# A change to a kernel

A Trainium2 kernel in Tile for eight cores. Each change is traced through the code before it is run; then its result is given, and at the end why.

## The inputs

From the reference program:

~~~python
D_MODEL = 1024
BATCH = 1
SEQ = 1024
DEPTH = 1
DEC_BATCH = 1
DEC_SEQ = 256
PAST_LEN = 128
D_MIX = D_MODEL
HEAD_DIM = 64
D_ATTN = D_MIX // 2
N_HEADS = D_ATTN // HEAD_DIM
N_KV_HEADS = 2
Q_PER_KV = N_HEADS // N_KV_HEADS
D_KV = N_KV_HEADS * HEAD_DIM
D_CONV = D_MIX - D_ATTN
CONV_WIDTH = 31
CONV_PAD = CONV_WIDTH // 2
D_IN = D_ATTN + 2 * D_KV + 2 * D_CONV
N_EXPERTS = 16
CAPACITY_FACTOR = 2
D_EXPERT = D_MODEL
GRID_W = 64
ROPE_THETA = 10000.0
ROPE_AXIS_DIM = HEAD_DIM // 2
Q_BLOCK = 128
EPS = 1e-6
kernel_name = "hybrid_conformer_axialgqa_ec_moe_encoder"
_drawn_inputs = setup_float32
def setup_float32(seed: int = 0) -> dict:
    key = jax.random.key(0)
    ks = jax.random.split(key, 24)
    f32 = jnp.float32
    nrm = lambda k, shape, sc: jax.random.normal(k, shape, f32) * sc
    D = D_MODEL
    return {
        "x_prompt": nrm(ks[0], (BATCH, SEQ, D), 1.0),
        "x_sample": nrm(ks[1], (DEC_BATCH, DEC_SEQ, D), 1.0),
        "c_prompt": nrm(ks[2], (BATCH, D), 1.0),
        "c_sample": nrm(ks[3], (DEC_BATCH, D), 1.0),
        "ada_w": nrm(ks[4], (DEPTH, D, 6 * D), 0.5 * D ** -0.5),
        "ada_b": nrm(ks[5], (DEPTH, 6 * D), 0.02),
        "norm_mix": 1.0 + nrm(ks[6], (DEPTH, D), 0.05),
        "w_in": nrm(ks[7], (DEPTH, D, D_IN), D ** -0.5),
        "q_norm": 1.0 + nrm(ks[8], (DEPTH, HEAD_DIM), 0.05),
        "k_norm": 1.0 + nrm(ks[9], (DEPTH, HEAD_DIM), 0.05),
        "conv_w": nrm(ks[10], (DEPTH, CONV_WIDTH, 1, D_CONV), CONV_WIDTH ** -0.5),
        "conv_b": nrm(ks[11], (DEPTH, D_CONV), 0.02),
        "conv_ln_g": 1.0 + nrm(ks[12], (DEPTH, D_CONV), 0.05),
        "conv_ln_b": nrm(ks[13], (DEPTH, D_CONV), 0.02),
        "w_out": nrm(ks[14], (DEPTH, D_MIX, D), D_MIX ** -0.5),
        "norm_ffn": 1.0 + nrm(ks[15], (DEPTH, D), 0.05),
        "w_router": nrm(ks[16], (DEPTH, D, N_EXPERTS), D ** -0.5),
        "w_gate": nrm(ks[17], (DEPTH, N_EXPERTS, D, D_EXPERT), D ** -0.5),
        "w_up": nrm(ks[18], (DEPTH, N_EXPERTS, D, D_EXPERT), D ** -0.5),
        "w_down": nrm(ks[19], (DEPTH, N_EXPERTS, D_EXPERT, D), D_EXPERT ** -0.5),
    }
def setup_float32(seed=0):
    import zlib
    import numpy as np
    out = dict(_drawn_inputs(seed))
    spreads = {}
    factors = {'ada_b': 3.94,
     'norm_mix': 6.786,
     'q_norm': 8.0,
     'k_norm': 8.0,
     'conv_b': 8.0,
     'conv_ln_g': 7.046,
     'conv_ln_b': 8.0,
     'norm_ffn': 5.212}
    for name, (base, spread) in spreads.items():
        noise = np.random.default_rng([zlib.crc32(name.encode()), seed]).standard_normal(out[name].shape)
        drawn = base * np.exp(spread * noise) if base else spread * noise
        out[name] = __import__('jax').numpy.asarray(drawn.astype(out[name].dtype))
    for name, factor in factors.items():
        out[name] = (out[name] * factor).astype(out[name].dtype)
    return out
def setup_inputs():
    return {k: jnp.asarray(v).astype(jnp.bfloat16) for k, v in setup_float32(0).items()}
~~~

## The kernel

This version passes the check below. Parts that the changes do not touch are left out, as marked.

~~~python
import numpy as np
from concourse import mybir
import concourse.bass as bass
C8 = ("core_a", "core_b", "hbm")
BF, F32, F16, F32R, I32 = (mybir.dt.bfloat16, mybir.dt.float32, mybir.dt.float16,
                           mybir.dt.float32r, mybir.dt.int32)
A = mybir.AluOpType
AF = mybir.ActivationFunctionType
X = mybir.AxisListType.X
G8 = [list(range(8))]
def input_shard_spec():
    return {
        "x_prompt": (None, C8, None),
        "x_sample": (None, C8, None),
        "c_prompt": (None, C8),
        "c_sample": (None, C8),
        "ada_w": (None, C8, None),
        "conv_w": (None, None, None, C8),
        "conv_b": (None, C8),
        "w_gate": (None, C8, None, None),
        "w_up": (None, C8, None, None),
        "w_down": (None, C8, None, None),
# ... lines 23 to 36 left out
def kernel(tc, ins, outs):
    nc = tc.nc
    V, S, T, P, SY = nc.vector, nc.scalar, nc.tensor, nc.gpsimd, nc.sync
# ... lines 40 to 55 left out
    SYNC = mybir.DependencyInfo(mybir.DependencyClass.Sync, mybir.DependencyReason.DATA)
    def bc(ap, shape):
        return ap.broadcast_to(shape)
    def after(inst, on):
        tc.add_manual_dep(inst.ins, on.ins.name, SYNC, reason="stage the loads")
        return inst
    def exchange(*moves):
        with tc.collective(replica_groups=G8, shared_outs=[m[0] for m in moves], sems=len(moves)) as cc:
            incs = [cc.remote_dma_broadcast_einops(o, i, remote_sem=s_, **{kind: pat})
                    for (o, i, kind, pat), s_ in zip(moves, cc.sems)]
            for (o, i, kind, pat), s_, n in zip(moves, cc.sems, incs):
                cc.wait_inc(s_, n, acquire=[o])
    A2A, AG = ("rearrange", "R p S f -> S p R f"), ("repeat", "R p f -> S p R f")
    with tc.sbuf_pool(name="wts", bufs=1) as wp, tc.sbuf_pool(name="per", bufs=1) as pp, \
            tc.tile_pool(name="dr", bufs=1, space=bass.MemoryType.DRAM) as dp:
        wo = wp.tile([128, 8, 1024], BF, name="wo")
        wg = [wp.tile([128, 8, 1024], BF, name="wg0"), None]
        wu = [wp.tile([128, 8, 1024], BF, name="wu0"), None]
        wd = [None, None]
        xo = pp.tile([128, 1024], BF, name="xo")
        xos = pp.tile([128, 256], BF, name="xos")
        md = pp.tile([128, 32, 2], F32, name="md")
        cst = pp.tile([128, 448], F32, name="cst")
        identf = pp.tile([128, 128], F32, name="identf")
        identh = pp.tile([128, 128], F16, name="identh")
        identb = pp.tile([128, 128], BF, name="identb")
        rcol = pp.tile([128, 74], F32, name="rcol")
        wr = pp.tile([128, 8, 16], BF, name="wr")
        idxb = pp.tile([128, 2], F32, name="idxb")
        tokc = pp.tile([128, 8], F32, name="tokc")
        rows_p = [pp.tile([128, 1024], F16, name=f"rowp{i}") for i in range(4)]
        rows_s = [pp.tile([128, 256], F16, name=f"rows{i}") for i in range(3)]
        mixT = pp.tile([128, 8, 160], F16, name="mixT")
        iota_s = pp.tile([128, 128], F16, name="iota_s")
        iota_a = pp.tile([128, 128], F16, name="iota_a")
        iota_t = pp.tile([128, 1024], F16, name="iota_t")
        eps = pp.tile([128, 1], F32, name="eps")
        def rsqrt(dst, tmp, src, scale):
            S.activation(tmp, src, AF.Ln, scale=scale, bias=eps[0:dst.shape[0]])
            return S.activation(dst, tmp, AF.Exp, scale=-0.5)
        def wload(wt, src, c0, c1):
            return [SY.dma_start(out=wt[:, c:c + 2], in_=src.rearrange("(k p) f -> p k f", p=128)[:, c:c + 2])
                    for c in range(c0, c1, 2)]
        with tc.sbuf_pool(name="ph1", bufs=1) as q1:
            with tc.psum_pool(name="ps1", bufs=1) as psp:
                def b1(nm, dt=F32, n=512):
                    return psp.tile([128, n], dt, name=nm, tag="b1", bufs=8)
                S.preload_act_table_set("natural_log_exp_and_others")
                zz = pp.tile([128, 512], BF, name="zz")
                V.memset(zz[:], 0.0)
                V.memset(eps[:], 1e-6)
                dif = q1.tile([128, 128], F32, name="dif")
                P.iota(dif[:], pattern=[[1, 128]], base=0, channel_multiplier=-1, allow_small_or_imprecise_dtypes=True)
                V.tensor_scalar(identf[:], dif[:], 0.0, None, op0=A.is_equal)
                V.tensor_copy(identb[:], identf[:])
                idi = V.tensor_copy(identh[:], identf[:])
                P.iota(iota_s[:], pattern=[[1, 128]], base=0, channel_multiplier=0, allow_small_or_imprecise_dtypes=True)
                P.iota(iota_a[:], pattern=[[-2, 128]], base=1023, channel_multiplier=0, allow_small_or_imprecise_dtypes=True)
                P.iota(iota_t[:], pattern=[[1, 1024]], base=0, channel_multiplier=0, allow_small_or_imprecise_dtypes=True)
                P.iota(tokc[:], pattern=[[128, 8]], base=0, channel_multiplier=1, allow_small_or_imprecise_dtypes=True)
                def warm(pw_, n, dep=None, w=512):
                    for i in range(n):
                        m = T.matmul(pw_[:, 0:w], lhsT=zz[:, 0:128], rhs=zz[:, 0:w], start=True, stop=True)
                        if dep is not None and i == 0:
                            after(m, dep)
                warm(b1("pw0"), 12)
                rc = q1.tile([128, 2], BF, name="rc")
                SY.dma_start(out=rc[:, 0:1], in_=ins["c_prompt"].rearrange("b p -> p b"))
                S.dma_start(out=rc[:, 1:2], in_=ins["c_sample"].rearrange("b p -> p b"))
                ada1 = q1.tile([128, 2048], BF, name="ada1")
                SY.dma_start(out=ada1[:], in_=ins["ada_w"][0][:, 0:2048])
                xs = q1.tile([32, 1024], BF, name="xs")
                SY.dma_start(out=xo[:], in_=ins["x_prompt"][0])
                SY.dma_start(out=xs[:], in_=ins["x_sample"][0])
                rows = q1.tile([74, 128], BF, name="rows")
                for a, n, nm in ((0, 8, "norm_mix"), (8, 8, "norm_ffn"), (16, 48, "ada_b"), (64, 4, "conv_ln_g"), (68, 4, "conv_ln_b")):
                    SY.dma_start(out=rows[a:a + n], in_=ins[nm][0].rearrange("(k p) -> k p", p=128))
                for i, nm in enumerate(("q_norm", "k_norm")):
                    SY.dma_start(out=rows[72 + i:73 + i].rearrange("p (h f) -> p h f", h=2),
                                 in_=bc(ins[nm][0:1, :].unsqueeze(1), [1, 2, 64]))
                SY.dma_start(out=cst[:], in_=const_d[:, :])
                rope = q1.tile([128, 2, 160], F32, name="rope")
                SY.dma_start(out=rope[:], in_=rope_d[bass.ds(pid, 1), :, :, :].rearrange("o p a b -> p (o a) b"))
                wrow = q1.tile([31, 64], BF, name="wrow")
                SY.dma_start(out=wrow[:], in_=ins["conv_w"][0].rearrange("w o c -> w (o c)"))
                cbr = q1.tile([1, 64], BF, name="cbr")
# ... lines 142 to 145 left out
                wk = q1.tile([128, 8, 256], BF, name="wk")
                wq = q1.tile([128, 8, 512], BF, name="wq")
                wgt = q1.tile([128, 8, 512], BF, name="wgt")
                wvl = q1.tile([128, 8, 512], BF, name="wvl")
                ada2 = wg[0][:, 0:4].rearrange("p a f -> p (a f)")
                cf = q1.tile([128, 2], F32, name="cf")
                cl = q1.tile([128, 2], F32, name="cl")
                sc = q1.tile([128, 2], F16, name="sc")
                with tc.issue_after(idi.ins):
                    V.tensor_scalar(cl[:], rc[:], -80.0, None, op0=A.max)
                S.activation(cf[:], cl[:], AF.Exp, scale=-1.0)
# ... lines 157 to 160 left out
                for j in range(16):
                    T.matmul(pm[:, 2 * j:2 * j + 2], lhsT=ada1[:, 128 * j:128 * j + 128], rhs=sc[:], start=True, stop=True)
                modp = q1.tile([128, 32], F32, name="modp")
                modi = V.tensor_copy(modp[:], pm[:, 0:32])
                mall = q1.tile([128, 8, 32], F32, name="mall")
                exchange((mall[:], modp[:], *AG))
                after(SY.dma_start(out=wk[:], in_=wv[:, :, 512:768]), modi)
                for c in range(0, 8, 4):
# ... lines 169 to 175 left out
                ssq = q1.tile([128, 2], F32, name="ssq")
                V.memset(ssq[:], 1.0)
                rst = q1.tile([128, 2], F32, name="rst")
                lnt = q1.tile([128, 2], F32, name="lnt")
                xn = q1.tile([128, 1024], F32, name="xn")
                xns = q1.tile([32, 1024], F32, name="xns")
# ... lines 182 to 192 left out
                def pxv(k):
                    return px[k // 2][:, 160 * (k % 2):160 * (k % 2) + 160]
# ... lines 195 to 197 left out
                g2m = q1.tile([128, 128], F32R, name="g2m")
                hsr = q1.tile([128, 128], F32R, name="hsr")
# ... lines 200 to 202 left out
                md1 = q1.tile([128, 16, 2], F32, name="md1")
                gs = q1.tile([128, 8, 2], F32, name="gs")
# ... lines 205 to 207 left out
                h32 = q1.tile([128, 8, 160], F32, name="h32", tag="h32", bufs=1)
                hh = q1.tile([128, 8, 160], F16, name="hh")
                hl = q1.tile([128, 8, 160], F16, name="hl")
# ... lines 211 to 225 left out
                def proj(dst, w, c0, part=2):
                    for k in range(8):
                        T.matmul(dst, lhsT=w[:, k, c0:c0 + 128], rhs=(hl if part == 1 else hh)[:, k],
                                 start=(k == 0 and part != 1), stop=(k == 7 and part != 0))
                sqk = q1.tile([64, 8, 2, 160], F32R, name="sqk")
                sva = q1.tile([64, 8, 2, 160], F16, name="sva")
                RVA = q1.tile([64, 8, 2, 160], F16, name="RVA")
                RQ = q1.tile([128, 8, 2, 160], F32R, name="RQ")
                RQS = q1.tile([128, 2, 256], F32R, name="RQS")
# ... lines 235 to 238 left out
                A2 = q1.tile([128, 1056 + 288], F16, name="A2")
                P.memset(A2[:], 0.0)
                C_, S_ = rope[:, 0:1], rope[:, 1:2]
# ... lines 242 to 251 left out
                for i, (n, w, offs, gcol) in enumerate(parts):
                    m = 160 * n
                    zq = q1.tile([128, 2, 160], F32R, name=f"zq{i}")
                    sq = q1.tile([128, 2, 160], F32R, name=f"sq{i}")
                    t1 = q1.tile([128, 2, 160], F32, name=f"ta{i}")
                    t2 = q1.tile([128, 2, 160], F32, name=f"tb{i}")
                    rs = q1.tile([128, 2, 160], F32, name=f"rs{i}")
                    def fl(t_):
                        return t_[:, 0:n].rearrange("p b f -> p (b f)")
# ... lines 261 to 281 left out
                gc = q1.tile([128, 8, 160], F32, name="gc", tag="h32", bufs=1)[:, 0:4]
# ... lines 283 to 301 left out
                vc = q1.tile([128, 1, 160], F16, name="vc")
# ... lines 303 to 307 left out
            with tc.psum_pool(name="ps2", bufs=1, reuse_waits="tile") as psp:
                def pS2(nm, dt=F32, n=1024):
                    return psp.tile([128, n], dt, name=nm, tag="pS", bufs=2)
                Ot = psp.tile([128, 512], F32, name="Ot")
                Mt = psp.tile([128, 512], F32, name="Mt")
                mx = q1.tile([128, 10], F32, name="mx")
                mixa = q1.tile([128, 8, 64], F16, name="mixa")
                smixa = q1.tile([32, 8, 64], F16, name="smixa")
                mixc = q1.tile([128, 8, 64], F16, name="mixc")
                smixc = q1.tile([32, 8, 64], F16, name="smixc")
                Ra = q1.tile([128, 8, 64], F16, name="Ra")
                Rsa = q1.tile([32, 8, 64], F16, name="Rsa")
                Rc = q1.tile([128, 8, 64], F16, name="Rc")
                Rsc = q1.tile([32, 8, 64], F16, name="Rsc")
                vaug = q1.tile([128, 10, 65], F16, name="vaug")
                P.memset(vaug[:, :, 64:65], 1.0)
                ones1 = q1.tile([1, 128], BF, name="ones1")
                V.memset(ones1[:], 1.0)
                mv = q1.tile([128, 2, 2], F32, name="mv")
                P.memset(mv[:], 1.0)
                def scores(t):
                    pS = pS2("pS")
                    if t < 8:
                        for c in range(2):
                            T.matmul(pS[:, 512 * c:512 * c + 512], lhsT=RQ[:, t, 0, 0:128], rhs=RQ[:, 4 * c:4 * c + 4, 1, 0:128],
                                     start=True, stop=True)
                    else:
                        T.matmul(pS[:, 0:256], lhsT=RQS[:, 0, 128 * (t - 8):128 * (t - 8) + 128], rhs=RQS[:, 1], start=True, stop=True)
                    return V.tensor_reduce(mx[:, t:t + 1], pS[:, 0:1024 if t < 8 else 256], axis=X, op=A.max)
                def maxrow(t0):
                    for j in range(2):
                        T.transpose(Mt[0:1, 256 + 128 * j:384 + 128 * j], mx[:, t0 + j:t0 + j + 1], identf[:])
                    if t0 < 8:
                        S.mul(RQ[64:65, t0:t0 + 2, 0, 0:128], Mt[0:1, 256:512].rearrange("p (a b) -> p a b", a=2), -1.0)
                    else:
                        S.mul(RQS[64:65, 0], Mt[0:1, 256:512], -1.0)
                def keys_exp(t0):
# ... lines 345 to 348 left out
                    for kt in range(0, nk, 2):
                        pT_ = psp.tile([128, 512], F32, name="pT", tag="pT", bufs=2)
# ... lines 351 to 353 left out
                        pe = q1.tile([128, 2, 256], F16, name="pe", tag="pe", bufs=8)
# ... lines 355 to 357 left out
                def values(t0, pes, behind=None):
# ... lines 359 to 367 left out
                    rc_ = q1.tile([128, 2, 1], F32, name="rc_", tag="rc_", bufs=2)
# ... lines 369 to 380 left out
                def conv(tiles):
                    for j, t in enumerate(tiles):
                        dst = Mt[:, 64 * j:64 * j + 64]
                        o = 128 * t if t < 8 else 1056 + 128 * (t - 8)
                        T.matmul(dst, lhsT=ones1[:], rhs=cbr[:], start=True, stop=False)
                        for i in range(16):
                            T.matmul(dst, lhsT=A2[:, o + 2 * i:o + 2 * i + 128], rhs=Wd[:, i], start=False, stop=(i == 15))
                    if tiles[0] < 8:
                        S.copy(mixc[:, tiles[0]:tiles[0] + 4].rearrange("p a b -> p (a b)"), Mt[:, 0:256])
                    else:
                        for s in range(4):
                            S.copy(smixc[:, s::4], Mt[32 * s:32 * s + 32, 0:128].rearrange("p (a f) -> p a f", a=2))
                for a in range(2):
                    P.tensor_copy(RQS[0:64, a].rearrange("p (r f) -> p r f", r=8), RQ[0:64, :, a, 128:160])
                Wd = q1.tile([128, 16, 64], BF, name="Wd")
                wcol = q1.tile([128, 16], BF, name="wcol")
# ... lines 397 to 405 left out
                modp2 = q1.tile([128, 64], F32, name="modp2")
                V.tensor_copy(modp2[:], pm2[:, 0:64])
                mall2 = q1.tile([128, 8, 64], F32, name="mall2")
# ... lines 409 to 412 left out
                vsm = q1.tile([64, 256], F16, name="vsm")
# ... lines 414 to 426 left out
                def stage(wt, src, c0, c1, on):
                    for i_ in wload(wt, src, c0, c1):
                        after(i_, on)
# ... lines 430 to 453 left out
                st = q1.tile([128, 2, 6], F32, name="st")
                rl = q1.tile([128, 2], F32, name="rl")
                yn = q1.tile([128, 512], F16, name="yn")
                yns = q1.tile([32, 512], F16, name="yns")
# ... lines 458 to 468 left out
                yf = q1.tile([128, 4, 160], F32, name="yf")[:]
                ye_ = q1.tile([128, 8, 160], F32, name="ye_", tag="h32", bufs=1)[:, 0:4]
# ... lines 471 to 487 left out
                g2c = q1.tile([128, 8, 2], F16, name="g2c")
                V.scalar_tensor_tensor(g2c[:], md[:, 16:24], 1.0, bc(rcol[:, 8:16].unsqueeze(2), [128, 8, 2]), op0=A.add, op1=A.mult)
                mdh = q1.tile([128, 32, 2], F16, name="mdh")
# ... lines 491 to 512 left out
        with tc.sbuf_pool(name="ph2", bufs=1, reuse_waits="tile") as q2, tc.psum_pool(name="ps3", bufs=1, reuse_waits="tile") as psp:
            def ps2(nm):
                return psp.tile([128, 1024], F32, name=nm, tag="b2", bufs=2)
            def ps1(nm, dt=F32, n=512):
                return psp.tile([128, n], dt, name=nm, tag="b1", bufs=4)
# ... lines 518 to 527 left out
            for nm, w_ in (("w_gate", wg), ("w_up", wu)):
                w_[1] = q2.tile([128, 8, 1024], BF, name=nm + "1")
            stage(wg[1], ins["w_gate"][0, 1], 0, 8, wcp)
            xh = q2.tile([128, 2, 1024], F32, name="xh", tag="krow", bufs=1)
            x1, ht, jk = xh[:, 0], xh[:, 1], xh[:, 1]
            x1s = q2.tile([128, 256], F32, name="x1s")
            s2 = q2.tile([128, 4], F32, name="s2")
            s2p = q2.tile([128, 1], F32, name="s2p")
# ... lines 536 to 541 left out
            r2 = q2.tile([128, 2], F32, name="r2")
            r2i = rsqrt(r2[:, 0:1], r2[:, 0:1], s2[:, 3:4], 1.0 / 1024)
            h2o = q2.tile([128, 1024], F16, name="h2o")
            h2so = q2.tile([128, 256], F16, name="h2so")
            h2n = q2.tile([32, 1024], F16, name="h2n")
            x1n = q2.tile([32, 8, 128], F16, name="x1n")
            x1h = q2.tile([128, 8, 128], F16, name="x1h")
            hts = q2.tile([128, 256], F32, name="hts")
# ... lines 550 to 568 left out
            h2T = q2.tile([128, 8, 128], F16, name="h2T")
            h2Ts = q2.tile([128, 8, 32], F16, name="h2Ts")
# ... lines 571 to 576 left out
            for k in range(8):
                T.transpose(phs[:, 32 * k:32 * k + 32], h2n[:, 128 * k:128 * k + 128], identh[0:32, 0:32])
            V.tensor_copy(h2Ts[:].rearrange("p a b -> p (a b)"), phs[:, 0:256])
            pl = ps1("pl")
            for k in range(8):
                T.matmul(pl[:, 0:16], lhsT=h2T[:, k], rhs=wr[:, k], start=(k == 0), stop=(k == 7))
# ... lines 583 to 585 left out
            af = q2.tile([128, 2, 16], F32, name="af")
            V.memset(af[:], 0.0)
            mm = q2.tile([128, 2], F32, name="mm")
            sm = q2.tile([128, 2], F32, name="sm")
            kx = q2.tile([128, 8, 4], F32, name="kx")
            V.memset(kx[:], 0.0)
            for i, n in ((0, 128), (1, 32)):
                lv = pl[0:n, 16 * i:16 * i + 16]
                V.tensor_reduce(mm[0:n, i:i + 1], lv, axis=X, op=A.max, negate=True)
                S.activation(af[0:n, i], lv, AF.Exp, bias=mm[0:n, i:i + 1], accum_out=sm[0:n, i:i + 1])
                V.reciprocal(sm[0:n, i:i + 1], sm[0:n, i:i + 1])
                V.tensor_scalar(af[0:n, i], af[0:n, i], sm[0:n, i:i + 1], 1e-30, op0=A.mult, op1=A.max)
                kv_ = kx[0:n, :, 2 * i:2 * i + 2]
                V.tensor_scalar(af[0:n, i].bitcast(I32), af[0:n, i].bitcast(I32), -1024, None, op0=A.bitwise_and)
                V.tensor_tensor(kv_.bitcast(I32), af[0:n, i].bitcast(I32).rearrange("p (a b) -> p a b", b=2),
                                bc(idxb[0:n, i:i + 1].bitcast(I32).unsqueeze(2), [n, 8, 2]), op=A.bitwise_or)
            kr = q2.tile([128, 8, 4], F32, name="kr")
            ks = q2.tile([32, 8, 4], F32, name="ks")
            h2ab = q2.tile([128, 10, 8, 128], BF, name="h2ab", tag="h2a", bufs=1)
            h2a = h2ab[:, 0:8].bitcast(F16).rearrange("p a b c -> p a (b c)")
            sd = dp.tile([8, 32, 1024], F16, name="sd")
            x1r = q2.tile([128, 8, 128], F16, name="x1r")
            x1rs = q2.tile([32, 8, 128], F16, name="x1rs")
            exchange((kr[:], kx[:], *A2A), (ks[:], kx[0:32], *A2A), (h2a, h2o[:], *AG),
                     (sd[:], h2n[:], "repeat", "R p f -> S R p f"))
            kcs = q2.tile([128, 2, 2], F32, name="kcs")
            h2s = q2.tile([128, 2, 1024], F16, name="h2s")
            SY.dma_start(out=h2s[:], in_=sd[:].rearrange("(h s) t d -> (s t) h d", h=2))
            krs = q2.tile([1, 512], F32, name="krs")
            oh = q2.tile([128, 2, 8, 128], F16, name="oh")
            gi = q2.tile([128, 2, 8, 2], F16, name="gi")
            rka = [q2.tile([128, 8], F32, name=f"rka{e}") for e in range(2)]
            rkv = [q2.tile([128, 8], F32, name=f"rkv{e}") for e in range(2)]
            ohs = q2.tile([128, 2, 2, 32], F16, name="ohs")
            gis = q2.tile([128, 2, 2, 2], F16, name="gis")
            rks = q2.tile([128, 2, 2], F32, name="rks")
            V.memset(rks[:], 0.0)
            xe = q2.tile([128, 2, 8, 160], F16, name="xe")
            sl_own = q2.tile([128, 2, 2], F32, name="sl_own")
            sls_own = q2.tile([32, 2, 2], F32, name="sls_own")
            krow = q2.tile([128, 2, 1024], F32, name="krow", tag="krow", bufs=1)
            jv = q2.tile([128, 1024], mybir.dt.uint8, name="jv")
            ja = q2.tile([128, 1024], BF, name="ja")
            ON_ACT = ((1, 3, 5, 7, 6), (1, 3, 5, 7))
            order = (0, 1, 2, 3, 5, 4, 7, 6)
            pk = [ps2(f"pk{e}") for e in range(2)]
            for e in range(2):
                for s in range(8):
                    krc = T.transpose(pk[e][:, 128 * s:128 * s + 128], bc(kr[:, s, e:e + 1], [128, 128]), identf[:])
            S.copy(krow[:, 0, 0:512], pk[0][:, 0:512])
            V.tensor_copy(krow[:, 0, 512:1024], pk[0][:, 512:1024])
            wd[0] = wo
            wd[1] = q2.tile([128, 8, 1024], BF, name="wd1")
            stage(wd[0], ins["w_down"][0, 0], 0, 8, krc)
            stage(wu[1], ins["w_up"][0, 1], 0, 8, krc)
            stage(wd[1], ins["w_down"][0, 1], 0, 8, krc)
            pks = ps1("pks")
            for e in range(2):
                for s in range(8):
                    T.transpose(pks[:, 256 * e + 32 * s:256 * e + 32 * s + 32], bc(ks[:, s, 2 + e:3 + e], [32, 128]), identf[0:32, 0:32])
            def compare(e, s):
                if s in ON_ACT[e]:
                    return S.activation(ja[:], krow[:, e], AF.Sign, scale=-1.0, bias=kr[:, s, e:e + 1], accum_out=rka[e][:, s:s + 1])
                return V.tensor_scalar(jv[:], krow[:, e], kr[:, s, e:e + 1], 0.0, op0=A.is_gt, op1=A.add, accum_out=rkv[e][:, s:s + 1])
            def onehot(e, s):
                on_a = s in ON_ACT[e]
                return V.tensor_scalar(oh[:, e, s], (iota_a if on_a else iota_s)[:], (rka if on_a else rkv)[e][:, s:s + 1], None, op0=A.is_equal)
            def chain(prev, steps):
                for f_, a_ in steps:
                    if prev is None:
                        prev = f_(*a_)
                    else:
                        with tc.issue_after(prev.ins):
                            prev = f_(*a_)
                return prev
            def gather(e):
                if e == 0:
                    bk = [ps1("pxe")[:] for _ in range(4)]
                else:
                    b2_ = [ps2("pxe2") for _ in range(2)]
                    bk = [b2_[i // 2][:, 512 * (i % 2):512 * (i % 2) + 512] for i in range(4)]
                pv2 = [b_[:, 0:320].rearrange("p (a c) -> p a c", a=2) for b_ in bk]
                for n, s in enumerate(order):
                    for k in range(8):
                        T.matmul(pv2[k // 2][:, k % 2, 0:128], lhsT=h2a[:, s, 128 * k:128 * k + 128], rhs=oh[:, e, s],
                                 start=(n == 0 and k % 2 == 0), stop=(n == 7), skip_group_check=True)
                for k in range(8):
                    for h in range(2):
                        T.matmul(pv2[k // 2][:, k % 2, 128:160], lhsT=h2s[:, h, 128 * k:128 * k + 128], rhs=ohs[:, e, h],
                                 start=False, stop=(h == 1), skip_group_check=True)
                r = []
                for k2 in range(4):
                    cp = (S.copy if k2 % 2 else V.tensor_copy)
                    if e == 0 and k2 % 2:
                        with tc.issue_after(la.ins):
                            r.append(cp(xe[:, e, 2 * k2:2 * k2 + 2], pv2[k2]))
                    else:
                        r.append(cp(xe[:, e, 2 * k2:2 * k2 + 2], pv2[k2]))
                return r[3], r[2]
            la = chain(None, [(compare, (0, s)) for s in ON_ACT[0]])
            lv = chain(None, [(compare, (0, 0)), (compare, (0, 2)), (onehot, (0, 0)), (onehot, (0, 1)), (onehot, (0, 2)), (compare, (0, 4)),
                              (onehot, (0, 3)), (onehot, (0, 5)), (onehot, (0, 4)), (onehot, (0, 7)), (onehot, (0, 6))])
            warm(ps1("wp_"), 3)
            with tc.issue_after(la.ins):
                la = S.copy(krs[:], pks[0:1])
            with tc.issue_after(la.ins):
                la = S.copy(krow[:, 1], pk[1][:])
            la = chain(la, [(compare, (1, 1)), (compare, (1, 3))])
            pkc = ps1("pkc")
            for e in range(2):
                for h in range(2):
                    T.transpose(pkc[:, 2 * h + e:2 * h + e + 1], krs[0:1, 256 * e + 128 * h:256 * e + 128 * h + 128], identf[0:1, 0:1])
            with tc.issue_after(lv.ins):
                V.tensor_copy(kcs[:].rearrange("p a b -> p (a b)"), pkc[:, 0:4])
            for e in range(2):
                for h in range(2):
                    V.tensor_scalar(jv[:, 0:256], pks[:, 256 * e:256 * e + 256], kcs[:, h, e:e + 1], 0.0, op0=A.is_gt, op1=A.add,
                                    accum_out=rks[:, e, h:h + 1])
                    V.tensor_scalar(ohs[:, e, h], iota_s[:, 0:32], rks[:, e, h:h + 1], None, op0=A.is_equal)
            ca, cv = gather(0)
            la = chain(ca, [(compare, (1, 5)), (compare, (1, 7))])
            lv = chain(cv, [(compare, (1, s)) for s in (0, 2, 4, 6)])
            for s in order:
                onehot(1, s)
            def slots():
                for e in range(2):
                    V.tensor_copy(gi[:, e, :, 0], kr[:, :, e])
                    V.tensor_copy(gi[:, e, :, 1], tokc[:])
                    V.tensor_copy(gis[:, e, :, 0], kcs[:, :, e])
                    V.tensor_copy(gis[:, e, :, 1], tokc[:, 0:2])
                    pg = ps1("pg")
                    for s in range(8):
                        T.matmul(pg[:, 0:2], lhsT=oh[:, e, s], rhs=gi[:, e, s], start=(s == 0), stop=(s == 7))
                    for h in range(2):
                        T.matmul(pg[0:32, 4:6], lhsT=ohs[:, e, h], rhs=gis[:, e, h], start=(h == 0), stop=(h == 1))
                    V.tensor_copy(sl_own[:, e], pg[:, 0:2])
                    V.tensor_copy(sls_own[:, e], pg[0:32, 4:6])
            g2s = q2.tile([128, 8], F32, name="g2s")
            V.tensor_copy(g2s[:], md[:, 24:32, 1])
            ys = [q2.tile([128, 8, 160], BF, name=f"ys{e}") for e in range(2)]
            yr = [q2.tile([128, 8, 160], BF, name=f"yr{e}") for e in range(2)]
            hid = [q2.tile([128, 8, 160], BF, name=f"hid{e}") for e in range(2)]
            def gate_up(e, hm=None):
                for f in range(8):
                    pgu = ps1("pgu")
                    for k in range(8):
                        T.matmul(pgu[:, 0:160], lhsT=wg[e][:, k, 128 * f:128 * f + 128], rhs=xe[:, e, k], start=(k == 0), stop=(k == 7))
                    for k in range(8):
                        m = T.matmul(pgu[:, 160:320], lhsT=wu[e][:, k, 128 * f:128 * f + 128], rhs=xe[:, e, k], start=(k == 0), stop=(k == 7))
                    sg = q2.tile([128, 160], F32, name="sg", tag="sg", bufs=3)
                    if e == 0 and f == 0:
                        with tc.issue_after(la.ins):
                            S.activation(sg[:], pgu[:, 0:160], AF.Silu)
                        with tc.issue_after(lv.ins):
                            hm = V.tensor_tensor(hid[e][:, f], pgu[:, 160:320], sg[:], op=A.mult)
                    else:
                        S.activation(sg[:], pgu[:, 0:160], AF.Silu)
                        with tc.issue_after(hm.ins):
                            hm = V.tensor_tensor(hid[e][:, f], pgu[:, 160:320], sg[:], op=A.mult)
                    for _ in range(4 if e else 0):
                        hm = scatter(hm)
                return m, hm
            def down(e):
                pyd = ps2("pyd")
                for c in range(2):
                    for f in range(8):
                        T.matmul(pyd[:, 512 * c:512 * c + 512], lhsT=hid[e][:, f, 0:128], rhs=wd[e][:, f, 512 * c:512 * c + 512],
                                 start=(f == 0), stop=(f == 7))
                    V.tensor_tensor(ys[e][:, 4 * c:4 * c + 4, 0:128], pyd[:, 512 * c:512 * c + 512].rearrange("p (r d) -> p r d", r=4),
                                    rows_p[3][:, 512 * c:512 * c + 512].rearrange("p (r d) -> p r d", r=4), op=A.mult)
                pys = ps1("pys")
                for k in range(8):
                    for f in range(8):
                        dm = T.matmul(pys[:, 32 * k:32 * k + 32], lhsT=wd[e][:, f, 128 * k:128 * k + 128], rhs=hid[e][:, f, 128:160],
                                      start=(f == 0), stop=(f == 7))
                V.tensor_tensor(ys[e][:, :, 128:160], pys[:, 0:256].rearrange("p (k c) -> p k c", k=8),
                                bc(g2s[:].unsqueeze(2), [128, 8, 32]), op=A.mult)
                return dm
            sl_all = q2.tile([128, 8, 4], F32, name="sl_all")
            sls_d = dp.tile([8, 32, 4], F32, name="sls_d")
            sls = q2.tile([128, 2, 4], F32, name="sls")
            gm, hm = gate_up(0)
            with tc.issue_after(gm.ins):
                gather(1)
            slots()
            exchange((sl_all[:], sl_own[:].rearrange("p a b -> p (a b)"), *AG),
                     (sls_d[:], sls_own[:].rearrange("p a b -> p (a b)"), "repeat", "R p f -> S R p f"),
                     (x1r[:], x1h[:], *A2A), (x1rs[:], x1n[:], *A2A))
            SY.dma_start(out=sls[:], in_=sls_d[:].rearrange("(h r) t x -> (r t) h x", h=2))
            down(0)
            exchange((yr[0][:], ys[0][:], *A2A))
            Gh = [wg[0], wu[0]]
            slv = sl_all[:].rearrange("p r (e c) -> p (r e) c", c=2)
            Gv = [w[:].bitcast(F16).rearrange("p a (b c) -> p (a b) c", b=2) for w in Gh]
            Gs = q2.tile([128, 2, 2, 256], F16, name="Gs")
            todo = [(p2, h, e) for p2 in range(2) for h in range(2) for e in range(p2, 18, 2)]
            def scatter(prev=None):
                if not todo:
                    return prev
                with tc.issue_after(prev.ins):
                    return scatter1()
            def scatter1():
                p2, h, e = todo.pop(0)
                if e >= 16:
                    return V.tensor_scalar(Gs[:, p2, h], iota_t[:, 0:256], sls[:, h, 2 * p2 + 1:2 * p2 + 2], sls[:, h, 2 * p2:2 * p2 + 1],
                                           op0=A.is_equal, op1=A.mult)
                return V.tensor_scalar(Gv[h][:, e], iota_t[:, 512 * h:512 * h + 512], slv[:, e, 1:2], slv[:, e, 0:1],
                                       op0=A.is_equal, op1=A.mult)
            for _ in range(8):
                hm = scatter(hm)
            gm, hm = gate_up(1, hm)
            while todo:
                hm = scatter(hm)
            dm = down(1)
            exchange((yr[1][:], ys[1][:], *A2A))
            osl = q2.tile([128, 10, 128], BF, name="osl")
            sel4 = q2.tile([32, 4, 128], F16, name="sel4")
            P.memset(sel4[:], 0.0)
            for j in range(4):
                P.tensor_copy(sel4[:, j, 32 * j:32 * j + 32], identh[0:32, 0:32])
            oall = q2.tile([128, 10, 8, 128], BF, name="oall", tag="h2a", bufs=1)
            pf = [ps1(f"pf{i}") for i in range(4)]
            pfs = ps2("pfs")
            ysT = q2.tile([128, 2, 2, 128], F16, name="ysT")
            def sample_rows(e):
                yst = q2.tile([128, 8, 32], BF, name=f"yst{e}")
                V.tensor_copy(yst[:], yr[e][:, :, 128:160])
                pyt = ps2("pyt").bitcast(BF)
                for h in range(2):
                    T.transpose(pyt[:, 128 * h:128 * h + 128], yst[:, 4 * h:4 * h + 4].rearrange("p a b -> p (a b)"), identb[:])
                S.copy(ysT[:, e].rearrange("p a b -> p (a b)"), pyt[:, 0:256])
            def sample_sum(e):
                for t in range(2):
                    for h in range(2):
                        T.matmul(pfs[:, 128 * t:128 * t + 128], lhsT=Gs[:, e, h, 128 * t:128 * t + 128], rhs=ysT[:, e, h],
                                 start=False, stop=(e == 1 and h == 1), skip_group_check=True)
            def prompt_sum(e, t):
                for r in range(8):
                    T.matmul(pf[t // 2][:, 128 * (t % 2):128 * (t % 2) + 128], lhsT=Gv[t // 4][:, 2 * r + e, 128 * (t % 4):128 * (t % 4) + 128],
                             rhs=yr[e][:, r, 0:128], start=False, stop=(e == 1 and r == 7), skip_group_check=True)
            with tc.issue_after(dm.ins):
              for t in range(8):
                T.matmul(pf[t // 2][:, 128 * (t % 2):128 * (t % 2) + 128], lhsT=identh[:], rhs=x1r[:, t], start=(t % 2 == 0), stop=False, skip_group_check=True)
            with tc.issue_after(dm.ins):
              for t in range(2):
                for j in range(4):
                    T.matmul(pfs[:, 128 * t:128 * t + 128], lhsT=sel4[:, j], rhs=x1rs[:, 4 * t + j], start=(t == 0 and j == 0), stop=False,
                             skip_group_check=True)
            sample_rows(0)
            for t in range(8):
# ... lines 836 to 838 left out
            for t in range(8):
                prompt_sum(1, t)
                if t % 2:
                    (V.tensor_copy if t % 4 == 1 else S.copy)(osl[:, t - 1:t + 1], pf[t // 2][:, 0:256].rearrange("p (a b) -> p a b", a=2))
            sample_sum(1)
            V.tensor_copy(osl[:, 8:10], pfs[:, 0:256].rearrange("p (a b) -> p a b", a=2))
            cuts = [(2 * i, 2 * i + 2) for i in range(5)]
            with tc.collective(replica_groups=G8, shared_outs=[oall[:]], sems=5) as cc:
                incs = []
                for (a, b), s_ in zip(cuts, cc.sems):
                    incs.append(cc.remote_dma_broadcast_einops(oall[:, a:b], osl[:, a:b], remote_sem=s_, repeat="R p t d -> S p t R d"))
                for (a, b), s_, i_ in zip(cuts, cc.sems, incs):
                    cc.wait_inc(s_, i_, acquire=[oall[:, a:b]])
            o0 = outs[0].rearrange("b (t p) d -> p (b t) d", p=128)
            o1 = outs[1].rearrange("b (t p) d -> p (b t) d", p=128)
            for t in range(0, 8, 2):
                (SY if t % 4 else S).dma_start(out=o0[:, t:t + 2], in_=oall[:, t:t + 2].rearrange("p t a b -> p t (a b)"))
            SY.dma_start(out=o1, in_=oall[:, 8:10].rearrange("p t a b -> p t (a b)"))
~~~

## The check

Each version is built for the chip and then run in the instruction-level simulator with its race detector on. The run must end, and the outputs must be finite and agree with the reference within bounds. A version can fail by a data race, a semaphore race, a deadlock, NaN or inf, wrong values, a read of memory that it has not written, or a refusal by the build. The simulator fills memory that was never written with NaN and refuses most reads of bytes that still belong to an earlier tile. Tile gives a tile its slot at its first write; tiles of one tag take their slots in the order in which the code first writes them, while other ready work may be reordered; a deadlock over slots is found when the kernel is built.

## Change 1, to the kernel above

~~~diff
--- before.py
+++ after.py
@@ -118,6 +118,7 @@
                         m = T.matmul(pw_[:, 0:w], lhsT=zz[:, 0:128], rhs=zz[:, 0:w], start=True, stop=True)
                         if dep is not None and i == 0:
                             after(m, dep)
+                    return m
                 warm(b1("pw0"), 12)
                 rc = q1.tile([128, 2], BF, name="rc")
                 SY.dma_start(out=rc[:, 0:1], in_=ins["c_prompt"].rearrange("b p -> p b"))
@@ -628,12 +629,14 @@
             ja = q2.tile([128, 1024], BF, name="ja")
             ON_ACT = ((1, 3, 5, 7, 6), (1, 3, 5, 7))
             order = (0, 1, 2, 3, 5, 4, 7, 6)
-            pk = [ps2(f"pk{e}") for e in range(2)]
-            for e in range(2):
-                for s in range(8):
-                    krc = T.transpose(pk[e][:, 128 * s:128 * s + 128], bc(kr[:, s, e:e + 1], [128, 128]), identf[:])
-            S.copy(krow[:, 0, 0:512], pk[0][:, 0:512])
-            V.tensor_copy(krow[:, 0, 512:1024], pk[0][:, 512:1024])
+            pk0 = [ps1(f"pk0{i}") for i in range(2)]
+            pk1 = ps2("pk1")
+            for s in range(8):
+                T.transpose(pk0[s // 4][:, 128 * (s % 4):128 * (s % 4) + 128], bc(kr[:, s, 0:1], [128, 128]), identf[:])
+            for s in range(8):
+                krc = T.transpose(pk1[:, 128 * s:128 * s + 128], bc(kr[:, s, 1:2], [128, 128]), identf[:])
+            la = S.copy(krow[:, 0, 0:512], pk0[0][:])
+            V.tensor_copy(krow[:, 0, 512:1024], pk0[1][:])
             wd[0] = wo
             wd[1] = q2.tile([128, 8, 1024], BF, name="wd1")
             stage(wd[0], ins["w_down"][0, 0], 0, 8, krc)
@@ -660,14 +663,19 @@
                 return prev
             def gather(e):
                 if e == 0:
-                    bk = [ps1("pxe")[:] for _ in range(4)]
+                    b2_ = ps2("pxe0")
+                    bk = [b2_[:, 0:512], b2_[:, 512:1024]] + [ps1("pxe")[:] for _ in range(2)]
                 else:
                     b2_ = [ps2("pxe2") for _ in range(2)]
                     bk = [b2_[i // 2][:, 512 * (i % 2):512 * (i % 2) + 512] for i in range(4)]
                 pv2 = [b_[:, 0:320].rearrange("p (a c) -> p a c", a=2) for b_ in bk]
+                gm, lv_ = wm, lv
                 for n, s in enumerate(order):
+                    if e == 0 and n == 2:
+                        gm, lv_ = sample_ranks(gm, lv)
                     for k in range(8):
-                        T.matmul(pv2[k // 2][:, k % 2, 0:128], lhsT=h2a[:, s, 128 * k:128 * k + 128], rhs=oh[:, e, s],
+                      with tc.issue_after(gm.ins):
+                        gm = T.matmul(pv2[k // 2][:, k % 2, 0:128], lhsT=h2a[:, s, 128 * k:128 * k + 128], rhs=oh[:, e, s],
                                  start=(n == 0 and k % 2 == 0), stop=(n == 7), skip_group_check=True)
                 for k in range(8):
                     for h in range(2):
@@ -679,34 +687,42 @@
                     if e == 0 and k2 % 2:
                         with tc.issue_after(la.ins):
                             r.append(cp(xe[:, e, 2 * k2:2 * k2 + 2], pv2[k2]))
+                    elif e == 0:
+                        with tc.issue_after(lv_.ins):
+                            r.append(cp(xe[:, e, 2 * k2:2 * k2 + 2], pv2[k2]))
                     else:
                         r.append(cp(xe[:, e, 2 * k2:2 * k2 + 2], pv2[k2]))
                 return r[3], r[2]
-            la = chain(None, [(compare, (0, s)) for s in ON_ACT[0]])
-            lv = chain(None, [(compare, (0, 0)), (compare, (0, 2)), (onehot, (0, 0)), (onehot, (0, 1)), (onehot, (0, 2)), (compare, (0, 4)),
-                              (onehot, (0, 3)), (onehot, (0, 5)), (onehot, (0, 4)), (onehot, (0, 7)), (onehot, (0, 6))])
-            warm(ps1("wp_"), 3)
+            la = chain(la, [(compare, (0, s)) for s in (1, 3)])
             with tc.issue_after(la.ins):
                 la = S.copy(krs[:], pks[0:1])
+            la = chain(la, [(compare, (0, s)) for s in (5, 7, 6)])
+            lv = chain(None, [(compare, (0, 0)), (compare, (0, 2)), (onehot, (0, 0)), (onehot, (0, 1)), (onehot, (0, 2)), (compare, (0, 4)),
+                              (onehot, (0, 3)), (onehot, (0, 5)), (onehot, (0, 4))])
+            wm = warm(ps1("wp_"), 3)
             with tc.issue_after(la.ins):
-                la = S.copy(krow[:, 1], pk[1][:])
+                la = S.copy(krow[:, 1], pk1[:])
             la = chain(la, [(compare, (1, 1)), (compare, (1, 3))])
-            pkc = ps1("pkc")
-            for e in range(2):
-                for h in range(2):
-                    T.transpose(pkc[:, 2 * h + e:2 * h + e + 1], krs[0:1, 256 * e + 128 * h:256 * e + 128 * h + 128], identf[0:1, 0:1])
-            with tc.issue_after(lv.ins):
-                V.tensor_copy(kcs[:].rearrange("p a b -> p (a b)"), pkc[:, 0:4])
-            for e in range(2):
-                for h in range(2):
-                    V.tensor_scalar(jv[:, 0:256], pks[:, 256 * e:256 * e + 256], kcs[:, h, e:e + 1], 0.0, op0=A.is_gt, op1=A.add,
-                                    accum_out=rks[:, e, h:h + 1])
-                    V.tensor_scalar(ohs[:, e, h], iota_s[:, 0:32], rks[:, e, h:h + 1], None, op0=A.is_equal)
+            def sample_ranks(gm, lv):
+                pkc = ps1("pkc")
+                with tc.issue_after(gm.ins):
+                    for e in range(2):
+                        for h in range(2):
+                            m = T.transpose(pkc[:, 2 * h + e:2 * h + e + 1], krs[0:1, 256 * e + 128 * h:256 * e + 128 * h + 128], identf[0:1, 0:1])
+                with tc.issue_after(lv.ins):
+                    lv = V.tensor_copy(kcs[:].rearrange("p a b -> p (a b)"), pkc[:, 0:4])
+                for e in range(2):
+                    for h in range(2):
+                        with tc.issue_after(lv.ins):
+                            V.tensor_scalar(jv[:, 0:256], pks[:, 256 * e:256 * e + 256], kcs[:, h, e:e + 1], 0.0, op0=A.is_gt, op1=A.add,
+                                            accum_out=rks[:, e, h:h + 1])
+                            lv = V.tensor_scalar(ohs[:, e, h], iota_s[:, 0:32], rks[:, e, h:h + 1], None, op0=A.is_equal)
+                    if e == 0:
+                        lv = chain(lv, [(onehot, (0, 7)), (onehot, (0, 6))])
+                return m, lv
             ca, cv = gather(0)
             la = chain(ca, [(compare, (1, 5)), (compare, (1, 7))])
-            lv = chain(cv, [(compare, (1, s)) for s in (0, 2, 4, 6)])
-            for s in order:
-                onehot(1, s)
+            lv = chain(cv, [(compare, (1, s)) for s in (0, 2, 4)])
             def slots():
                 for e in range(2):
                     V.tensor_copy(gi[:, e, :, 0], kr[:, :, e])
@@ -742,7 +758,11 @@
                         S.activation(sg[:], pgu[:, 0:160], AF.Silu)
                         with tc.issue_after(hm.ins):
                             hm = V.tensor_tensor(hid[e][:, f], pgu[:, 160:320], sg[:], op=A.mult)
-                    for _ in range(4 if e else 0):
+                    if e == 0 and f == 0:
+                        hm = chain(hm, [(compare, (1, 6))])
+                    if e == 0 and f == 1:
+                        hm = chain(hm, [(onehot, (1, s)) for s in order])
+                    for _ in range(3 if e else 0):
                         hm = scatter(hm)
                 return m, hm
             def down(e):
@@ -772,8 +792,6 @@
                      (sls_d[:], sls_own[:].rearrange("p a b -> p (a b)"), "repeat", "R p f -> S R p f"),
                      (x1r[:], x1h[:], *A2A), (x1rs[:], x1n[:], *A2A))
             SY.dma_start(out=sls[:], in_=sls_d[:].rearrange("(h r) t x -> (r t) h x", h=2))
-            down(0)
-            exchange((yr[0][:], ys[0][:], *A2A))
             Gh = [wg[0], wu[0]]
             slv = sl_all[:].rearrange("p r (e c) -> p (r e) c", c=2)
             Gv = [w[:].bitcast(F16).rearrange("p a (b c) -> p (a b) c", b=2) for w in Gh]
@@ -793,6 +811,9 @@
                                        op0=A.is_equal, op1=A.mult)
             for _ in range(8):
                 hm = scatter(hm)
+            with tc.issue_after(hm.ins):
+                down(0)
+            exchange((yr[0][:], ys[0][:], *A2A))
             gm, hm = gate_up(1, hm)
             while todo:
                 hm = scatter(hm)
@@ -822,10 +843,7 @@
             def prompt_sum(e, t):
                 for r in range(8):
                     T.matmul(pf[t // 2][:, 128 * (t % 2):128 * (t % 2) + 128], lhsT=Gv[t // 4][:, 2 * r + e, 128 * (t % 4):128 * (t % 4) + 128],
-                             rhs=yr[e][:, r, 0:128], start=False, stop=(e == 1 and r == 7), skip_group_check=True)
-            with tc.issue_after(dm.ins):
-              for t in range(8):
-                T.matmul(pf[t // 2][:, 128 * (t % 2):128 * (t % 2) + 128], lhsT=identh[:], rhs=x1r[:, t], start=(t % 2 == 0), stop=False, skip_group_check=True)
+                             rhs=yr[e][:, r, 0:128], start=(e == 0 and r == 0 and t % 2 == 0), stop=(e == 1 and r == 7), skip_group_check=True)
             with tc.issue_after(dm.ins):
               for t in range(2):
                 for j in range(4):
@@ -839,7 +857,7 @@
             for t in range(8):
                 prompt_sum(1, t)
                 if t % 2:
-                    (V.tensor_copy if t % 4 == 1 else S.copy)(osl[:, t - 1:t + 1], pf[t // 2][:, 0:256].rearrange("p (a b) -> p a b", a=2))
+                    V.tensor_tensor(osl[:, t - 1:t + 1], pf[t // 2][:, 0:256].rearrange("p (a b) -> p a b", a=2), x1r[:, t - 1:t + 1], op=A.add)
             sample_sum(1)
             V.tensor_copy(osl[:, 8:10], pfs[:, 0:256].rearrange("p (a b) -> p a b", a=2))
             cuts = [(2 * i, 2 * i + 2) for i in range(5)]
~~~

### Trace

1. Hunks in order.
 - `warm` returns its last matmul.
 - `pk` (two b2 tiles) becomes `pk0` (two b1 tiles) and `pk1` (one b2 tile); the first `krow` copies read `pk0`, and `la` starts at the ACT copy.
 - `gather(0)` takes one b2 tile and two b1 tiles instead of four b1, chains its prompt matmuls by `issue_after`, and calls `sample_ranks` at n == 2.
 - Its even copies are queued behind `lv_`. The `krs` copy moves between ACT compares; `pkc`, `kcs`, `rks`, `ohs` and `onehot` (0,7),(0,6) move into `sample_ranks`.
 - Compare (1,6) and the expert-1 one-hots move into `gate_up(0)`; scatters per f go from 4 to 3.
 - `down(0)` and its exchange move behind eight scatters.
 - The identity seeds of `pf` go away; `prompt_sum` opens the banks and `x1r` is added at evacuation on VectorE.

2. `warm`: `m` is bound whenever n > 0; the printed calls use 12 and 3. Matmuls have `.ins`, as `dm.ins` and `krc` already need. Other calls are in left-out lines and can only ignore the result.

3. `pk0`. For s = 0..3, `pk0[0][:, 128*s:...]` covers columns 0..511; for s = 4..7, s % 4 covers 0..511 of `pk0[1]`. Each tile is 512 F32 = 2 KiB, one bank. Both full reads are of written columns, and they land in `krow[:,0,0:512]` and `[512:1024]`, the old layout. ACT reads one bank and VectorE another. `pk1` has all eight blocks before `S.copy(krow[:, 1], pk1[:])`. `krc` is still the last of these transposes, so the staged loads keep their order.

4. Are b1 slots enough (four)? First writes run: `pk00`, `pk01`, `pks`, `wp_`, `pxe` a (n=0, k=4), `pxe` b (n=0, k=6), `pkc` (n=2), then `pgu`. `pks` is live until the `rks` instructions inside `sample_ranks`, and those need `kcs`, hence `pkc`. So `pks`, both `pxe` and `pkc` must be live together: four. `pk00` and `pk01` are freed by the two `krow` copies, and `wp_` has no reader and is freed by its three matmuls. Three free slots serve three new tiles. With slots drawn from whatever is free, this closes. A strict rotation would put `pkc` on the slot of `pks` and lock; the pool hands out free slots rather than rotating, so that reading is not followed.

5. b2 (two slots): `pk1`, `pxe0`, `pxe2` twice, `pyd`, `pyd`, `pfs`, `pyt` twice. `pxe0` fits beside `pk1`. The `pxe2` pair needs `krow[:,1]` copied and the `pxe0` copies done, neither of which depends on `gather(1)`. `pyd` for expert 0 needs a `pxe2` released by copies of `gather(1)`, traced before it. Total PSUM is 4 + 4 banks, unchanged.

6. Do the queue edges of `gather(0)` form a cycle? PE: warm, n=0 (`oh[0,0]`), n=1 (`oh[0,1]`, an ACT rank), four `pkc` transposes, n=2 (s=2), 3, 5, 4, 7, 6, then sample columns. VectorE: compares 0, 2, one-hots 0, 1, 2, compare 4, one-hots 3, 5, 4, `kcs`, two rank/one-hot pairs for e=0, one-hots 7, 6, two pairs for e=1, then even copies. ACT: compares 1, 3, `krs`, 5, 7, 6, `krow[:,1]`, (1,1), (1,3), odd copies.
 `kcs` waits for PE after n=1, which needs only one-hots already ahead of it. `pkc` waits for `krs`, which waits for `pks` only. Matmuls n=6, 7 need one-hots 7, 6, after `kcs`, with `pkc` already done. The even copies need all matmuls, none of which waits on a copy. Every edge points forward.

7. Names in `gather`. `lv`, `la`, `wm` come from the enclosing scope and exist at the call; `gm` and `lv_` are local. In `gather(1)`, n == 2 does not trigger. There the chain from `wm` is nested in the outer `issue_after(gm.ins)`; all these edges point to earlier PE instructions. If the inner block masked the outer, only placement would change, because data dependencies and slots still guard the operands.

8. Accumulation in `gather(0)`: `pxe0` halves are two separate banks. At n=0, k=0 clears the bits of bank 0 and k=1 finds its columns clear and overwrites; k=2, 4, 6 do the same in the other banks. The Trainium skill's PSUM page says a start clears the whole bank's bits, so later starts would do damage; there is only one per bank. Sample columns 128..159 with start=False overwrite on h=0 and add on h=1. These matmuls are outside the chain, but they follow in code and touch the same bank of the same tile, so TensorE keeps queue order. Columns 0..319 are all written before being read.

9. Are all ranks and one-hots produced before use? Expert 0: ACT 1,3,5,7,6, VectorE 0,2,4; one-hots 0,1,2,3,5,4 then 7,6: eight. Since `sample_ranks` runs before the n=2 trips are traced, `oh[0,7]` and `oh[0,6]` have writers ahead of their readers. Expert 1: ACT 1,3 and 5,7; VectorE 0,2,4, then 6 at f=0. The eight one-hots come at f=1, ahead of `gather(1)` and `slots()` in code. `krow` keeps its slot until compare (1,6), and no later tile wants that tag.

10. `gate_up(0)`: at f=0, `hm` sits behind `lv` = compare (1,4), then compare (1,6). At f=1 the product is followed by eight one-hots; f=2's product follows. The one-hots need ACT compares (1,5),(1,7), which precede the first Silu. The `pgu` tiles only wait longer; no cycle.

11. Scatter count: 2 × 2 × 9 = 36. Eight early, 8 × 3 = 24 in `gate_up(1)`, and the `while` takes 4. The first is p2=0, h=0, e=0, the eighth e=14. They write `wg[0]`; its readers in `gate_up(0)` were traced before, so the overwrite is ordered. `sl_all` comes from the exchange above, and `Gh`, `slv`, `Gv`, `scatter` are all defined before the eight calls.

12. `down(0)` under `issue_after(hm.ins)`: only VectorE instructions gain edges. Its products now stand behind scatters that wait on the slot exchange. That exchange needs `sl_own`, `sls_own`, `x1h`, `x1n`, none from `down(0)`, so no core holds back its send. The order of the two exchanges is unchanged. `ys[0]` is still written wholly before its exchange: columns 0..127 from `pyd`, 128..159 from `pys`.

13. `pf` without seeds. For t=0, e=0, r=0, start is true: bank bits clear, columns 0..127 overwritten. r=1..7 add. t=1, r=0 has start false, its bits are clear, so it overwrites, and r=1..7 add. t=6 and 7 do likewise in `pf3`. With e=1 all add. Could t=1 run ahead of t=0's start? Both are TensorE writes into one tile and bank, kept in code order. The e=0 calls stand in left-out lines 836 to 838, only partly visible; the unchanged calls must cover all t for the earlier sums to have been complete.

14. Slot effect of the lost `issue_after(dm.ins)` on `pf`: the tiles are b1, first written after `pys` of `down(1)`. The fourth `pf` may wait for `pys` to be evacuated, which depends on `hid[1]`, not on `pf`. No later b1 tile exists. Waiting on `yr[0]` on PE depends on nothing in `down(1)`.

15. Evacuation: `V.tensor_tensor(osl[:, t-1:t+1], pf..., x1r[:, t-1:t+1], op=A.add)`. All are [128,2,128]; one PSUM input, which the PSUM page of the Trainium skill allows, and one SBUF input, output SBUF. `x1r` was received in the slot exchange with acquire and has its own memory, unoverwritten. The old seed `identh` × `x1r[:, t]` is the same addend, so values agree up to rounding. `pf` columns 0..255 are written.

16. Weighing. No missing writer, illegal operand or cycle appears. The riskiest access is the first write of `pkc` while `pks` and both `pxe` are live; `warm(ps1("wp_"), 3)` leaves a readerless tile whose slot closes the count at four. Second is the unseeded `pf`, closed by `start=(e == 0 and r == 0 and t % 2 == 0)`. The remaining doubt is how slots are assigned and the unseen lines. The expectation is that the version passes.

Verdict before the run: it passes the check (chance of passing: 83 in 100).

### Result

The version passed the check.

## Why change 1 passed

A near version deadlocked:

~~~text
concourse.bass_interp.DeadlockException: Deadlock detected!
Tile pxe_1483 (needed by I-1490, InstMatmult from kernel.py::677) is waiting for a slot of tag 'b1' of pool 'ps3' (bufs=4); all of that tag's slots are held by pks_1441, pxe_1480, pxe_1481, pxe_1482.
If the tiles on a line above must be live at the same time, raise bufs= for their tag or give some of them another tag.
Core 0, ins I-1491, InstMatmult from kernel.py::677 deadlocked waiting for instruction I-1490, InstMatmult from kernel.py::677 to start in instruction I-1491
Core 0, ins I-1492, InstMatmult from kernel.py::677 deadlocked waiting for instruction I-1491, InstMatmult from kernel.py::677 to start in instruction I-1492
[cut]
~~~

From that version to this one:

~~~diff
--- before.py
+++ after.py
@@ -664,5 +664,6 @@
             def gather(e):
                 if e == 0:
-                    bk = [ps1("pxe")[:] for _ in range(4)]
+                    b2_ = ps2("pxe0")
+                    bk = [b2_[:, 0:512], b2_[:, 512:1024]] + [ps1("pxe")[:] for _ in range(2)]
                 else:
                     b2_ = [ps2("pxe2") for _ in range(2)]
~~~

The easiest place to break was tag `b1` of `ps3`, four slots. `pks` must live until `sample_ranks` has read it, and that function also needs `pkc`. `gather(0)` calls it only at `n == 2`, and `issue_after(gm.ins)` puts the `pkc` transposes behind the matmuls of n = 0 and 1.

In the near version, `bk = [ps1("pxe")[:] for _ in range(4)]` asks for four `b1` tiles in the first trip. The message shows the slots held by `pks_1441, pxe_1480, pxe_1481, pxe_1482` while `pxe_1483` waits. From the code, `pks` is released only after `kcs`, which needs `pkc`, which is queued behind the matmuls of the fourth `pxe`. The chain is closed, and Tile's build finds it.

This version has `b2_ = ps2("pxe0")` plus two `pxe`. Then `pks`, two `pxe` and `pkc` make exactly four, and `pxe0` takes the `b2` slot beside `pk1`.

The rule comes from the message: tiles of a tag that must be live together may not outnumber its `bufs`. In the kernel before the change, four `pxe` were safe because `pkc` and the reads of `pks` came before `gather(0)`, with nothing tying them to its matmuls.

On a chip. No chip run of this version is shown, and a pass in the simulator leaves that open.

The trace in hindsight. Step 4 decided it, with the count of `pks`, two `pxe` and `pkc` as four, and step 6 showed that the queue edges close no cycle. Step 6 is false in one place: `krs` "waits for `pks` only". The copy stands under `issue_after(la.ins)`, so on ACT it is also queued behind compares (0,1) and (0,3); those do not wait on `pkc`, so no cycle arises. Step 4 assumed that slots are taken from whatever is free; the pass bears that out, since a strict rotation would put `pkc` on the slot of `pks`. Step 13 rested on the left-out calls for e = 0, and the pass agrees with it.

To carry over. When work that releases a PSUM tile is moved inside a loop and queued behind that loop's matmuls, count the tiles of its tag that are still live at that point, the one to be released among them, plus those the moved work needs, and compare with `bufs`.
